# A change to a kernel

A Trainium2 kernel in Tile for eight cores. Each change is traced through the code before it is run; then its result is given, and at the end why.

## The inputs

From the reference program:

~~~python
D_MODEL = 1024
BATCH = 1
SEQ = 512
DEPTH = 1
DEC_BATCH = 1
DEC_SEQ = 1024
PAST_LEN = 128
GRID_W = 64
N_Q_HEADS = 16
N_KV_HEADS = 4
HEAD_DIM = 64
Q_BLOCK = 128
ROPE_THETA = 10000.0
AXIS_DIM = HEAD_DIM // 2
Q_WIDTH = N_Q_HEADS * HEAD_DIM
KV_WIDTH = N_KV_HEADS * HEAD_DIM
SSM_WIDTH = 512
SSM_GROUP = 16
N_SSM_GROUPS = SSM_WIDTH // SSM_GROUP
SSM_STATE = 64
N_DIRECTIONS = 2
STEP_MIN = 1e-3
STEP_MAX = 1e-1
D_FF = 4 * D_MODEL
EPS = 1e-6
IN_WIDTH = Q_WIDTH + 2 * KV_WIDTH + SSM_WIDTH + 2 * D_MODEL
SPLIT_POINTS = (
    Q_WIDTH,
    Q_WIDTH + KV_WIDTH,
    Q_WIDTH + 2 * KV_WIDTH,
    Q_WIDTH + 2 * KV_WIDTH + SSM_WIDTH,
    Q_WIDTH + 2 * KV_WIDTH + SSM_WIDTH + D_MODEL,
)
kernel_name = "hybrid_gated_s5_axial_gqa_encoder"
~~~

The reference program's inputs, by name, type and shape, before any split over the cores:

~~~text
x_prompt: bfloat16 [1, 512, 1024]
x_sample: bfloat16 [1, 1024, 1024]
norm_mix: bfloat16 [1, 1024]
w_in: bfloat16 [1, 1024, 4096]
q_norm: bfloat16 [1, 64]
k_norm: bfloat16 [1, 64]
w_attn_proj: bfloat16 [1, 1024, 1024]
ssm_lambda_re: bfloat16 [1, 2, 32, 64]
ssm_lambda_im: bfloat16 [1, 2, 32, 64]
ssm_log_step: bfloat16 [1, 2, 32]
ssm_b_re: bfloat16 [1, 2, 32, 64, 16]
ssm_b_im: bfloat16 [1, 2, 32, 64, 16]
ssm_c_re: bfloat16 [1, 2, 32, 16, 64]
ssm_c_im: bfloat16 [1, 2, 32, 16, 64]
ssm_d: bfloat16 [1, 512]
w_glu_a: bfloat16 [1, 512, 1024]
w_glu_b: bfloat16 [1, 512, 1024]
w_out: bfloat16 [1, 1024, 1024]
norm_mlp: bfloat16 [1, 1024]
w_ff1: bfloat16 [1, 1024, 4096]
w_ff2: bfloat16 [1, 4096, 1024]
~~~

## The kernel

This version passes the check below. Parts that the changes do not touch are left out, as marked.

~~~python
import numpy as np
import ml_dtypes
import concourse.bass as bass
from concourse import mybir
from concourse.alu_op_type import AluOpType as A
ACT = mybir.ActivationFunctionType
BF = mybir.dt.bfloat16
F32 = mybir.dt.float32
FH = mybir.dt.float16
AX = mybir.AxisListType.X
PI = float(np.pi)
TWO_PI = float(2 * np.pi)
# ... lines 13 to 27 left out
def _tables():
    p = np.arange(128)
    tok = np.zeros((128, 12), np.int64)
# ... lines 31 to 34 left out
    inv = 10000.0 ** (-np.arange(0, 32, 2, dtype=np.float64) / 32)
    ang = np.concatenate([(tok // 64)[..., None] * inv, (tok % 64)[..., None] * inv], -1)
    rope = np.concatenate([np.cos(ang).reshape(128, -1), np.sin(ang).reshape(128, -1)], 1).astype(np.float16)
    mag = np.zeros((128, 19))
    an = np.zeros((128, 19))
    for i in range(10):
        mag[:64, i] = an[:64, i] = min(i, 8)
        mag[64:, i] = an[64:, i] = min(9 - i, 8)
    for t in range(8):
# ... lines 44 to 53 stand in the diff
    par = np.stack([np.arange(128) % 2 == 0, np.arange(128) % 2 == 1], 1).astype(np.float64)
    bfc = np.concatenate([ident, 2 * ident, np.ones((128, 128)), id16, par, np.tile(np.eye(128)[:, :16], (1, 8))], 1).astype(ml_dtypes.bfloat16)
    return rope, small, bfc
def kernel(tc, ins, outs):
    nc = tc.nc
    V, S, G, T = nc.vector, nc.scalar, nc.gpsimd, nc.tensor
    rope_np, small_np, bfc_np = _tables()
    rope_d = nc.inline_tensor(rope_np, name="c_rope")
    small_d = nc.inline_tensor(small_np, name="c_small")
    bfc_d = nc.inline_tensor(bfc_np, name="c_bf")
    pid = nc.sync.partition_id()
    taup = (pid % 2) * 4 + pid // 2
    def dump(name, ap):
        if DBG:
            d = nc.dram_tensor("dbg_" + name, list(ap.shape), ap.dtype)
            nc.sync.dma_start(out=d[:], in_=ap)
    w_in = ins["w_in"][0].rearrange("(k p) f -> p k f", p=128)
    x_s = ins["x_sample"][0].rearrange("(n t) d -> n t d", t=8)
    x_p = ins["x_prompt"][0].rearrange("(n t) d -> n t d", t=8)
    from contextlib import ExitStack
    es = ExitStack()
    es.enter_context(tc.manual_schedule())
    keep = es.enter_context(tc.sbuf_pool(name="keep", bufs=1))
# ... lines 77 to 84 left out
        return pb.tile([128, 1024], dt, name="psb")
    ab = ExitStack()
    pool = ab.enter_context(tc.sbuf_pool(name="ab", bufs=1))
    pw = ab.enter_context(tc.sbuf_pool(name="abw", bufs=2))
    qs = ExitStack()
    qp = qs.enter_context(tc.sbuf_pool(name="qp", bufs=1))
    pq3 = qs.enter_context(tc.sbuf_pool(name="pq3", bufs=3))
    wq = qp.tile([128, 8, 320], BF, name="wq")
    gT = keep.tile([128, 16], BF, name="gT")
# ... lines 94 to 100 stand in the diff
    dcol = pool.tile([16, 4], BF, name="dcol")
    gqk = pool.tile([128, 128], BF, name="gqk")
    rp = pool.tile([128, 2, 12, 32], FH, name="rp")
    xTt = [wts.tile([128, 4096], BF, name="w") for _ in range(3)]
    xTv = [t[:].rearrange("p (t k n) -> p t k n", t=4, k=8) for t in xTt]
    x_pt = ins["x_prompt"][0].rearrange("(p j) d -> p j d", j=4)
    xo_s = keep.tile([128, 1024], BF, name="xo_s")
    xo_p = keep.tile([128, 1024], BF, name="xo_p")
    ncd = es.enter_context(nc.allow_non_contiguous_dma(reason="parameter columns"))
    nc.sync.dma_start(out=wq[:, :, 0:128], in_=w_in[:, :, bass.ds(pid * 128, 128)])
    nc.sync.dma_start(out=wq[:, :, 128:192], in_=w_in[:, :, bass.ds((pid // 2) * 64 + 1024, 64)])
    nc.sync.dma_start(out=wq[:, :, 192:256], in_=w_in[:, :, bass.ds((pid // 2) * 64 + 1280, 64)])
    nc.sync.dma_start(out=wq[:, :, 256:320], in_=w_in[:, :, bass.ds(pid * 64 + 1536, 64)])
    nc.scalar.dma_start(out=rp[:], in_=rope_d[:].rearrange("p (a t d) -> p a t d", a=2, t=12))
    nc.scalar.dma_start(out=gqk[:, 0:64], in_=ins["q_norm"][0].partition_broadcast(128))
    nc.scalar.dma_start(out=gqk[:, 64:128], in_=ins["k_norm"][0].partition_broadcast(128))
    S.preload_act_table_set("natural_log_exp_and_others")
    for j in range(4):
        nc.sync.dma_start_transpose(out=xTv[2][:, j], in_=x_pt[:, j, :])
    for t in range(8):
        nc.sync.dma_start_transpose(out=xTv[t // 4][:, t % 4], in_=x_s[:, t, :])
        if t == 3:
            nc.sync.dma_start(out=xo_s[:], in_=x_s[:, bass.ds(pid, 1), :])
            nc.sync.dma_start(out=xo_p[:], in_=x_p[:, bass.ds(taup, 1), :].broadcast_to([64, 2, 1024]))
    nc.gpsimd.dma_start(out=gT[:, 0:8], in_=ins["norm_mix"][0].rearrange("(k p) -> p k", p=128))
    for d in range(2):
        r = slice(64 * d, 64 * d + 64)
        nc.gpsimd.dma_start(out=prm[r, 8:12], in_=ins["ssm_log_step"][0, d].partition_broadcast(64))
        nc.gpsimd.dma_start(out=prm[r, 4:8], in_=ins["ssm_lambda_im"][0, d].rearrange("g p -> p g"))
        nc.gpsimd.dma_start(out=prm[r, 0:4], in_=ins["ssm_lambda_re"][0, d].rearrange("g p -> p g"))
    nc.gpsimd.dma_start(out=sm[:], in_=small_d[:])
    nc.gpsimd.dma_start(out=cb[:], in_=bfc_d[:])
    for d in range(2):
        r = slice(64 * d, 64 * d + 64)
        nc.gpsimd.dma_start(out=bri[r, 0], in_=ins["ssm_b_re"][0, d].rearrange("g p c -> p g c"))
        nc.gpsimd.dma_start(out=bri[r, 1], in_=ins["ssm_b_im"][0, d].rearrange("g p c -> p g c"))
    for a, nm in enumerate(("ssm_c_re", "ssm_c_im")):
# ... lines 138 to 144 left out
    OT = keep.tile([128, 8, 192], BF, name="OT")
# ... lines 146 to 149 left out
    parf = pool.tile([128, 2], F32, name="parf")
    G.tensor_copy(out=idenh[:], in_=ident)
    idenh = idenh[:]
    G.tensor_copy(out=parf[:], in_=par)
    Va = pool.tile([128, 12, 65], BF, name="Va")
    kTa = pool.tile([65, 12, 128], FH, name="kTa")
    G.memset(Va[:, :, 64:65], 1.0)
    G.memset(kTa[64:65], 1.0)
# ... lines 158 to 163 stand in the diff
    tq2 = pool.tile([128, 2, 4], F32, name="tq2")
    th, th8 = tt2[:, 0], tt2[:, 1]
    NP = 19
    mag = pool.tile([128, 4, NP], F32, name="mag")
# ... lines 168 to 174 stand in the diff
    V.tensor_copy(out=grow[:, 0, 1], in_=gqk[:, 64:128])
    gs0 = grow[:, 0].rearrange("p h (a b) -> p (h a) b", b=2)
    gs1 = grow[:, 1].rearrange("p h (a b) -> p (h a) b", b=2)
    V.tensor_scalar_mul(out=gs1[:, :, 0], in0=gs0[:, :, 1], scalar1=-1.0)
    V.tensor_copy(out=gs1[:, :, 1], in_=gs0[:, :, 0])
    CS = [qp.tile([128, 12, 192], FH, name=f"CS{a}") for a in range(2)]
    for a in range(2):
        if a == 1:
            V.tensor_copy(out=gTf[:, 0:8], in_=gT[:, 0:8])
            for k in range(8):
                if k in (0, 2, 3, 5, 6):
                    V.tensor_scalar_mul(out=wqs[:, k, :], in0=wq[:, k, :], scalar1=gTf[:, k:k + 1])
                else:
                    S.activation(out=wqs[:, k, :], in_=wq[:, k, :], func=ACT.Copy, scale=gTf[:, k:k + 1])
        for h, c in ((0, 0), (1, 2)):
            V.tensor_tensor(out=CS[a][:, :, 64 * c:64 * c + 64].rearrange("p t (d b) -> p t d b", b=2),
                            in0=rp[:, a].unsqueeze(3).broadcast_to([128, 12, 32, 2]),
                            in1=grow[:, a, h].rearrange("p (d b) -> p d b", b=2).unsqueeze(1).broadcast_to([128, 12, 32, 2]), op=A.mult)
        G.tensor_copy(out=CS[a][:, :, 64:128], in_=CS[a][:, :, 0:64])
    V.tensor_copy(out=pf[:], in_=prm[:])
    lre, lim = pf[:, 0:4], pf[:, 4:8]
    S.activation(out=step[:], in_=pf[:, 8:12], func=ACT.Exp)
    def wrap(t, q):
        M = 12582912.0
        V.tensor_scalar(out=q, in0=t, scalar1=1.0 / TWO_PI, scalar2=M, op0=A.mult, op1=A.add)
        V.tensor_scalar(out=q, in0=q, scalar1=M, scalar2=-TWO_PI, op0=A.subtract, op1=A.mult)
        V.tensor_tensor(out=t, in0=q, in1=t, op=A.add)
    def bg(ap):
        return ap.unsqueeze(1).broadcast_to([128, 4, NP])
    V.tensor_mul(out=re1[:], in0=lre, in1=step[:])
    V.tensor_mul(out=th, in0=lim, in1=step[:])
    V.tensor_scalar(out=th8, in0=th, scalar1=8.0, scalar2=None, op0=A.mult)
    wrap(tt2[:], tq2[:])
    V.tensor_tensor(out=mag[:], in0=bg(e_m), in1=re1[:].unsqueeze(2).broadcast_to([128, 4, NP]), op=A.mult)
    V.tensor_tensor(out=ang[:, 1], in0=bg(e_a), in1=th.unsqueeze(2).broadcast_to([128, 4, NP]), op=A.mult)
    V.tensor_scalar(out=ang[:, 0], in0=ang[:, 1], scalar1=PI / 2, scalar2=None, op0=A.add)
    wrap(ang[:], anq[:])
# ... lines 212 to 218 stand in the diff
    bb = pool.tile([128, 2, 4, 16], F32, name="bb")
    G.tensor_tensor(out=t1, in0=lre, in1=lre, op=A.mult)
# ... lines 221 to 230 stand in the diff
        junk = pw.tile([128, 1024], BF, name="junk")
        S.activation(out=junk[:], in_=xo_s[:], func=ACT.Square, accum_out=ssq[:, 0:1])
        junk2 = pw.tile([128, 1024], BF, name="junk")
        S.activation(out=junk2[:], in_=xo_p[:], func=ACT.Square, accum_out=ssq[:, 1:2])
        G.tensor_scalar(out=ssq[:], in0=ssq[:], scalar1=1.0 / 1024, scalar2=EPS, op0=A.mult, op1=A.add)
        S.activation(out=rsx[:], in_=ssq[:], func=ACT.Ln)
        S.activation(out=rsx[:], in_=rsx[:], func=ACT.Exp, scale=-0.5)
    def own_norm():
        xn_s = pw.tile([128, 1024], FH, name="junk")
        S.activation(out=xn_s[:], in_=xo_s[:], func=ACT.Copy, scale=rsx[:, 0:1])
        xn_p = pw.tile([128, 1024], FH, name="junk")
        S.activation(out=xn_p[:], in_=xo_p[:], func=ACT.Copy, scale=rsx[:, 1:2])
        return xn_s, xn_p
    def own_t(xn_s, xn_p):
        gmix = gTf[:, 0:8]
        pt = PBH(FH)
        for k in range(8):
            T.transpose(out=pt[:, k * 128:(k + 1) * 128], in_=xn_s[:, k * 128:(k + 1) * 128], identity=idenh)
        pt2 = PBH(FH)
        for k in range(8):
            T.transpose(out=pt2[:, k * 128:(k + 1) * 128], in_=xn_p[:, k * 128:(k + 1) * 128], identity=idenh)
        V.tensor_tensor(out=xn_own[:, :, 0:128], in0=pt[:].rearrange("p (k n) -> p k n", k=8),
                        in1=gmix.unsqueeze(2).broadcast_to([128, 8, 128]), op=A.mult)
        V.tensor_tensor(out=xn_own[:, :, 128:192], in0=pt2[:].rearrange("p (k n h) -> p k n h", k=8, h=2)[:, :, :, 0],
                        in1=gmix.unsqueeze(2).broadcast_to([128, 8, 64]), op=A.mult)
    def wtile(src):
        t = wts.tile([128, 4096], BF, name="w")
        return t[:].rearrange("p (k f) -> p k f", k=src.shape[1]), src
    def wload(ts, after=None):
        tv, src = ts
        i = nc.sync.dma_start(out=tv, in_=src)
# ... lines 262 to 265 left out
    def wload2(src, after=None):
        return wload(wtile(src), after)
    def gates(i, mm, defer=False):
        ps = PB()
        for m2 in range(2):
            m = 2 * mm + m2
            for k in range(8):
                T.matmul(ps[:, m2 * 192:(m2 + 1) * 192], lhsT=wg[i][:, k, m * 128:(m + 1) * 128], rhs=xn_own[:, k, :],
                         start=(k == 0), stop=(k == 7))
        dst = tA if i < 2 else tS
        m0 = (i % 2) * 4 + 2 * mm
        if defer:
            return lambda: S.activation(out=dst[:, m0:m0 + 2, :], in_=ps[:, 0:384].rearrange("p (a b) -> p a b", a=2), func=ACT.Tanh, scale=0.5)
        S.activation(out=dst[:, m0:m0 + 2, :], in_=ps[:, 0:384].rearrange("p (a b) -> p a b", a=2), func=ACT.Tanh, scale=0.5)
# ... lines 280 to 291 left out
    def qkvu(pair):
        ps = PA()
        for i in range(2):
            t = 2 * pair + i
            for k in range(8):
                T.matmul(ps[:, i, 0:320], lhsT=xTv[t // 4][:, t % 4, k, :], rhs=wqs[:, k, :], start=(k == 0), stop=(k == 7))
        t0 = 2 * pair
        ts = slice(t0, t0 + 2)
        qk = ps[:, :, 0:192]
        qf = pq3.tile([128, 2, 192], F32, name="qf")
        S.activation(out=qf[:], in_=qk, func=ACT.Copy)
        sq = pq3.tile([128, 2, 192], FH, name="sq")
        S.activation(out=sq[:], in_=qk, func=ACT.Square, scale=0.125)
        S.activation(out=vu[:, ts], in_=ps[:, :, 192:320], func=ACT.Copy)
        b_ = pq3.tile([128, 2, 192], F32, name="b_")
        bbuf[pair] = b_
        G.tensor_tensor(out=b_[:].rearrange("p t (a b) -> p t a b", b=2),
                        in0=qf[:].rearrange("p t (a b) -> p t a b", b=2)[:, :, :, ::-1],
                        in1=CS[1][:, ts, :].rearrange("p t (a b) -> p t a b", b=2), op=A.mult)
        V.tensor_tensor(out=a_all(t0), in0=qf[:], in1=CS[0][:, ts, :], op=A.mult)
        V.tensor_reduce(out=rqk[:, ts], in_=sq[:].rearrange("p t (h d) -> p t h d", h=3), axis=AX, op=A.add)
    def qkadd(pair):
        a_ = a_all(2 * pair)
        V.tensor_tensor(out=a_, in0=a_, in1=bbuf[pair][:], op=A.add)
# ... lines 316 to 318 left out
    bbr = scrw[:, 0:1024].rearrange("p (a g f) -> p a g f", a=2, g=4)
    WB = scrw[:, 1024:2048].rearrange("p (a g t c) -> p a g t c", a=2, g=4, t=8)
    Kx = scrw[:, 2048:3008].rearrange("p (g f) -> p g f", g=4)
    def wb_bar():
        G.tensor_tensor(out=bb[:, 0], in0=fr.unsqueeze(2).broadcast_to([128, 4, 16]), in1=bri[:, 0], op=A.mult)
        u1 = Gs[:, 0, 0:1, 0:64].rearrange("p o (g c) -> p (o g) c", g=4)
        u2 = Gs[:, 0, 1:2, 0:64].rearrange("p o (g c) -> p (o g) c", g=4)
        G.tensor_tensor(out=u1, in0=fi.unsqueeze(2).broadcast_to([128, 4, 16]), in1=bri[:, 1], op=A.mult)
        G.tensor_tensor(out=bb[:, 0], in0=bb[:, 0], in1=u1, op=A.subtract)
        G.tensor_tensor(out=bb[:, 1], in0=fr.unsqueeze(2).broadcast_to([128, 4, 16]), in1=bri[:, 1], op=A.mult)
        G.tensor_tensor(out=u2, in0=fi.unsqueeze(2).broadcast_to([128, 4, 16]), in1=bri[:, 0], op=A.mult)
        G.tensor_tensor(out=bb[:, 1], in0=bb[:, 1], in1=u2, op=A.add)
        for a in range(2):
            G.tensor_copy(out=bbr[:, a].rearrange("p g (t c) -> p g t c", t=8), in_=bb[:, a].unsqueeze(2).broadcast_to([128, 4, 8, 16]))
    def wb_mul():
        sh = [128, 4, 8, 16]
        br, bi = (bb[:, a].unsqueeze(2).broadcast_to(sh) for a in range(2))
        pr, pi = (P[:, a, :, 10:18].unsqueeze(3).broadcast_to(sh) for a in range(2))
        wt_ = [qp.tile([128, 4, 8, 16], F32, name=f"wt{i}") for i in range(2)]
        G.tensor_tensor(out=wt_[0][:], in0=pr, in1=br, op=A.mult)
        G.tensor_tensor(out=wt_[1][:], in0=pi, in1=bi, op=A.mult)
        G.tensor_tensor(out=WB[:, 0], in0=wt_[0][:], in1=wt_[1][:], op=A.subtract)
        G.tensor_tensor(out=wt_[0][:], in0=pr, in1=bi, op=A.mult)
        G.tensor_tensor(out=wt_[1][:], in0=pi, in1=br, op=A.mult)
        G.tensor_tensor(out=WB[:, 1], in0=wt_[0][:], in1=wt_[1][:], op=A.add)
    def b_bar():
        for a in range(2):
            G.tensor_tensor(out=P[:, a], in0=P[:, a], in1=mag[:], op=A.mult)
        G.tensor_scalar(out=nr, in0=P[:, 0, :, 18], scalar1=-1.0, scalar2=None, op0=A.add)
        G.tensor_copy(out=ni, in_=P[:, 1, :, 18])
        G.tensor_tensor(out=t1, in0=nr, in1=lre, op=A.mult)
        G.tensor_tensor(out=t2, in0=ni, in1=lim, op=A.mult)
        G.tensor_tensor(out=t1, in0=t1, in1=t2, op=A.add)
        G.tensor_tensor(out=fr, in0=t1, in1=den, op=A.mult)
        G.tensor_tensor(out=t1, in0=ni, in1=lre, op=A.mult)
        G.tensor_tensor(out=t2, in0=nr, in1=lim, op=A.mult)
        G.tensor_tensor(out=t1, in0=t1, in1=t2, op=A.subtract)
        G.tensor_tensor(out=fi, in0=t1, in1=den, op=A.mult)
# ... lines 357 to 367 stand in the diff
    msx = pool.tile([128, 12], F32, name="msx")
    rs = pool.tile([128, 12], F32, name="rs")
# ... lines 370 to 378 stand in the diff
        i0 = cc.remote_dma_broadcast_einops(rsall[:], ssq[:], remote_sem=r0, repeat="R p f -> S p R f")
        qkvu(1)
        qkadd(0)
        qkvu(2)
        qkadd(1)
# ... lines 384 to 392 stand in the diff
    V.tensor_scalar_mul(out=tq[:], in0=rpr[:, :, 0], scalar1=parf[:, 0:1])
    lastx = V.scalar_tensor_tensor(out=msx[:, 8:12], in0=rpr[:, :, 1], scalar=parf[:, 1:2], in1=tq[:], op0=A.mult, op1=A.add)
    wg[1], wg[2] = wload(wg[1], lastx), wload(wg[2])
    wg.append(wload(wtile(w_in[:, :, 3584:4096])))
# ... lines 397 to 409 stand in the diff
            T.transpose(out=pc[:, a * 64:(a + 1) * 64], in_=cn[:, a, :], identity=ident[0:64, 0:64])
        pd = PB()
        T.matmul(pd[:, 0:4], lhsT=rep[0:16, :], rhs=dcol[:], start=True, stop=True)
        S.activation(out=cT[:].rearrange("p a g c -> p (a g c)"), in_=pc[:, 0:128], func=ACT.Copy)
        S.activation(out=dpp[:], in_=pd[:, 0:4], func=ACT.Copy)
    def zmul():
        G.tensor_copy(out=gTf[:, 8:16], in_=gT[:, 8:16])
# ... lines 417 to 429 stand in the diff
    def uscale(t0, nt):
        ts = slice(t0, t0 + nt)
        u = vu[:, ts, 64:128].rearrange("p t (g c) -> p g t c", g=4)
        rb = rs[:, ts].unsqueeze(1).unsqueeze(3).broadcast_to([128, 4, nt, 16])
        if t0 < 8:
            G.tensor_tensor(out=Us[:], in0=u, in1=rb, op=A.mult)
        else:
            for i in range(2):
                G.tensor_tensor(out=Up[:, :, i], in0=u, in1=rb, op=A.mult)
    def qkfin(t):
        tt = slice(t, t + 2)
        V.tensor_tensor(out=kr[:, tt, 0, :], in0=a_all(t)[:, :, 128:192],
                        in1=rqk[:, tt, 2:3].broadcast_to([128, 2, 64]), op=A.mult)
        V.tensor_tensor(out=qab[:, tt, :].rearrange("p t (h d) -> p t h d", h=2),
                        in0=a_all(t)[:, :, 0:128].rearrange("p t (h d) -> p t h d", h=2),
                        in1=rqk[:, tt, 0:2].unsqueeze(3).broadcast_to([128, 2, 2, 64]), op=A.mult)
        G.tensor_copy(out=kr[:, tt, 1, :], in_=kr[:, tt, 0, :])
        G.tensor_copy(out=qr65[:, tt, :, 0:64], in_=qab[:, tt, :].rearrange("p t (h d) -> p t h d", h=2))
    kT2 = pool.tile([128, 12, 128], FH, name="kT2")
    qT2 = pool.tile([128, 12, 128], FH, name="qT2")
    def qkT(t0, nt):
        p1 = PBH(FH)
        p2 = PBH(FH)
        for i in range(nt):
            T.transpose(out=p1[:, i * 128:(i + 1) * 128], in_=kr[:, t0 + i].rearrange("p a d -> p (a d)"), identity=idenh)
        for i in range(nt):
            T.transpose(out=p2[:, i * 128:(i + 1) * 128], in_=qab[:, t0 + i], identity=idenh)
        S.activation(out=qT2[:, t0:t0 + nt].rearrange("p t n -> p (t n)"), in_=p2[:, 0:nt * 128], func=ACT.Copy)
        V.tensor_copy(out=kT2[:, t0:t0 + nt].rearrange("p t n -> p (t n)"), in_=p1[:, 0:nt * 128])
        G.tensor_copy(out=kTa[0:64, t0:t0 + nt], in_=kT2[0:64, t0:t0 + nt])
    o_sb = qab
    def smax(t, kt0, nkt):
        if nkt == 4:
            ps = PA()
            for h in range(2):
                r = slice(64 * h, 64 * h + 64)
                T.matmul(ps[:, h, :], lhsT=qT2[r, t, :], rhs=kT2[r, kt0:kt0 + 4].rearrange("p t n -> p (t n)"), start=True, stop=True)
            V.tensor_reduce(out=qr65[:, t, :, 64], in_=ps[:], axis=AX, op=A.max, negate=True)
        else:
            pp = [PA(), PA()]
            for c in range(2):
                for h in range(2):
                    r = slice(64 * h, 64 * h + 64)
                    T.matmul(pp[h][:, c, :], lhsT=qT2[r, t, :],
# ... lines 474 to 476 left out
    class Att:
        def __init__(self, t0, kt0, nkt):
            self.t0, self.kt0, self.nkt = t0, kt0, nkt
        def qta(self, h):
            p1 = PBH(FH)
            for i in range(4):
                T.transpose(out=p1[0:65, i * 128:(i + 1) * 128], in_=qr65[:, self.t0 + i, h, :], identity=idenh)
            q = pw.tile([65, 512], FH, name=f"qTa{h}")
            S.activation(out=q[:], in_=p1[0:65, 0:512], func=ACT.Copy)
            return q
        def tr(self):
            self.q = [self.qta(h) for h in range(2)]
            self.PT = [None, None]
        def st(self, h, k0, k1):
            if k0 == 0:
                self.PT[h] = p3.tile([128, 8, 512], BF, name="PT")
            for kt in range(k0, k1):
                ps = PB()
                T.matmul(ps[:], lhsT=kTa[:, self.kt0 + kt, :], rhs=self.q[h][:], start=True, stop=True)
                S.activation(out=self.PT[h][:, kt, :], in_=ps[:], func=ACT.Exp)
        def pv(self, h):
            t0 = self.t0
            po = PB()
            for i in range(4):
                for kt in range(self.nkt):
                    T.matmul(po[:, i * 65:(i + 1) * 65], lhsT=self.PT[h][:, kt, i * 128:(i + 1) * 128], rhs=Va[:, self.kt0 + kt, :],
# ... lines 503 to 505 left out
            V.reciprocal(out=rc[:], in_=po4[:, :, 64])
            V.tensor_tensor(out=o_sb[:, t0:t0 + 4, 64 * h:64 * h + 64], in0=po4[:, :, 0:64],
                            in1=rc[:].unsqueeze(2).broadcast_to([128, 4, 64]), op=A.mult)
        def fin(self):
            t0 = self.t0
            p1 = PBH(FH)
            for i in range(4):
                T.transpose(out=p1[:, i * 128:(i + 1) * 128], in_=o_sb[:, t0 + i, :], identity=idenh)
            if t0 < 8:
                S.activation(out=OT[:, t0:t0 + 4, 0:128], in_=p1[:, 0:512].rearrange("p (s n) -> p s n", s=4), func=ACT.Copy)
            else:
                for h in range(2):
                    S.activation(out=OT[:, h::2, 128:192],
                                 in_=p1[:, 0:512].rearrange("p (j n h) -> p j n h", j=4, h=2)[:, :, :, h], func=ACT.Copy)
    UT = pool.tile([128, 4, 192], BF, name="UT")
# ... lines 521 to 527 stand in the diff
            for a in range(2):
                T.transpose(out=pc[:, (2 * g + a) * 128:(2 * g + a + 1) * 128],
                            in_=WB[:, a, g].rearrange("p t c -> p (t c)"), identity=ident)
        S.activation(out=WBT[:].rearrange("p g a m -> p (g a m)"), in_=pc[:], func=ACT.Copy)
# ... lines 532 to 541 stand in the diff
        S.activation(out=Kx[:, :, 128:240], in_=f4[:, :, 16:128], func=ACT.Copy)
        zz = pool.tile([128, 4, 16], F32, name="zz")
        for g in range(4):
            V.scalar_tensor_tensor(out=zz[:, g], in0=id16, scalar=dpp[:, g:g + 1], in1=f4[:, g, 0:16], op0=A.mult, op1=A.add)
# ... lines 546 to 557 stand in the diff
            T.transpose(out=p1[:, g * 128:(g + 1) * 128], in_=Us[:, g].rearrange("p s c -> p (s c)"), identity=ident)
        for g in range(4):
            T.transpose(out=p1[:, 512 + g * 128:512 + (g + 1) * 128], in_=Up[:, g].rearrange("p a j c -> p (a j c)"), identity=ident)
        S.activation(out=UT[:, :, 0:128], in_=p1[:, 0:512].rearrange("p (g n) -> p g n", g=4), func=ACT.Copy)
        up = p1[:, 512:1024].rearrange("p (g n h) -> p g n h", g=4, h=2)
        S.activation(out=UT[0:64, :, 128:192], in_=up[0:64, :, :, 0], func=ACT.Copy)
        S.activation(out=UT[64:128, :, 128:192], in_=up[64:128, :, :, 1], func=ACT.Copy)
    def ssm_s(gg):
        pss = [PB() for _ in range(2)]
# ... lines 567 to 573 stand in the diff
            m = [Gs[:, 0, 2 * i:2 * i + 2], Gs[:, 1, 2 * i:2 * i + 2]]
            V.tensor_tensor(out=m[0], in0=sv, in1=cph[:, 0, g].unsqueeze(1).broadcast_to([128, 2, 192]), op=A.mult)
            V.tensor_tensor(out=m[1], in0=sv, in1=cph[:, 1, g].unsqueeze(1).broadcast_to([128, 2, 192]), op=A.mult)
            G.tensor_tensor(out=Gd[:, 0, g], in0=m[0][:, 0], in1=m[1][:, 1], op=A.add)
            G.tensor_tensor(out=Gd[:, 1, g], in0=m[0][:, 1], in1=m[1][:, 0], op=A.subtract)
# ... lines 579 to 593 stand in the diff
        G.tensor_tensor(out=x2, in0=Gs[:, 0], in1=cph[:, 1], op=A.mult)
        V.tensor_tensor(out=x3, in0=Gs[:, 1], in1=cph[:, 1], op=A.mult)
        V.tensor_tensor(out=Hs[:, 0], in0=x1, in1=x3, op=A.subtract)
        G.tensor_tensor(out=x4, in0=Gs[:, 1], in1=cph[:, 0], op=A.mult)
        V.tensor_tensor(out=Hs[:, 1], in0=x2, in1=x4, op=A.add)
    def ssm_y():
        for gg in range(2):
            ps = PB()
            for i in range(2):
# ... lines 603 to 613 stand in the diff
    qkT(8, 4)
    smax(8, 8, 4)
    smax(9, 8, 4)
    gates(1, 0)
    qkT(0, 8)
    smax(10, 8, 4)
    smax(11, 8, 4)
    zbuild()
    vscale(8, 4)
    vscale(0, 8)
    b_bar()
# ... lines 625 to 630 stand in the diff
    seg_zero(G, d0)
    qs.close()
# ... lines 633 to 638 stand in the diff
    smax(1, 0, 8)
    aP.st(0, 0, 4)
    wat = [wload2(ins["w_attn_proj"][0].rearrange("(k p) f -> p k f", p=128)[:, :, 512 * i:512 * i + 512]) for i in range(2)]
    wglu = []
    for nm in ("w_glu_a", "w_glu_b"):
        t = wts.tile([128, 4096], BF, name="w")
        tv = t[:].rearrange("p (g f) -> p g f", g=4)
        src = ins[nm][0].rearrange("(r g c) f -> r c g f", r=8, g=4)
        for r in range(8):
            nc.sync.dma_start(out=tv[16 * r:16 * r + 16], in_=src[r])
# ... lines 649 to 656 left out
    aA.tr()
# ... lines 658 to 663 left out
    smax(5, 0, 8)
    aA.st(0, 6, 8)
    ssm_wbt()
    aA.st(1, 0, 2)
    smax(6, 0, 8)
    aA.st(1, 2, 4)
    aA.pv(0)
    aA.st(1, 4, 6)
# ... lines 672 to 683 stand in the diff
    gates(2, 1)
# ... lines 685 to 691 stand in the diff
    ssm_y()
    with tc.collective(replica_groups=GROUP, shared_outs=[yx[:], OTx[:]], sems=2) as cc:
        ry, ro = cc.sems
        i0 = cc.remote_dma_broadcast_einops(yx[:], yT[:], remote_sem=ry, rearrange="R (S c) g n -> S (R c) g n", sizes={"c": 16})
        aB.pv(1)
        aB.fin()
        gates(3, 0)
        gates(3, 1)
        i1 = cc.remote_dma_broadcast_einops(OTx[:], OT[:], remote_sem=ro, rearrange="R p S n -> S p R n")
# ... lines 701 to 704 left out
    dump("M", M[:])
# ... lines 706 to 719 left out
    G.tensor_copy(out=idf[:], in_=ident)
    def v2(ps):
        return ps[:, 0:384].rearrange("p (a b) -> p a b", a=2)
    def mmgroup(ps, m2, wt, m, rhs, nk, last=True):
        for k in range(nk):
            T.matmul(ps[:, m2 * 192:(m2 + 1) * 192], lhsT=wt[:, k, m * 128:(m + 1) * 128], rhs=rhs[:, k, :],
                     start=(k == 0), stop=(last and k == nk - 1))
    tS1 = dp.tile([128, 8, 192], F32, name="tS1")
    G.tensor_scalar(out=tS1[:], in0=tS[:], scalar1=0.5, scalar2=0.5, op0=A.mult, op1=A.add)
    for mm in range(4):
# ... lines 730 to 735 left out
        S.activation(out=tb[:], in_=v2(psb), func=ACT.Tanh, scale=0.5)
        t3 = dw.tile([128, 2, 192], F32, name="t3")
        g3 = V.scalar_tensor_tensor(out=t3[:], in0=tb[:], scalar=1.0, in1=v2(psa), op0=A.add, op1=A.mult)
        glu0 = g3 if mm == 0 else glu0
        V.tensor_tensor(out=tM[:, 2 * mm:2 * mm + 2], in0=tS1[:, 2 * mm:2 * mm + 2], in1=t3[:], op=A.mult)
    for mm in range(4):
# ... lines 742 to 745 left out
        V.scalar_tensor_tensor(out=t4[:], in0=tA[:, 2 * mm:2 * mm + 2], scalar=1.0, in1=v2(ps), op0=A.add, op1=A.mult)
        V.tensor_tensor(out=mT[:, 2 * mm:2 * mm + 2], in0=t4[:], in1=tM[:, 2 * mm:2 * mm + 2], op=A.add)
# ... lines 748 to 751 left out
    for mm in range(4):
        ps = PB()
        for m2 in range(2):
            m = 2 * mm + m2
            mmgroup(ps, m2, wo[mm // 2], m % 4, mT, 8, last=False)
            T.matmul(ps[:, m2 * 192:m2 * 192 + 128], lhsT=xo_s[:, m * 128:(m + 1) * 128], rhs=ident2, start=False, stop=False)
            T.matmul(ps[:, m2 * 192 + 128:m2 * 192 + 192], lhsT=xo_p[:, m * 128:(m + 1) * 128], rhs=ident2[:, 0:128:2], start=False, stop=True)
        ms = slice(2 * mm, 2 * mm + 2)
        S.activation(out=x2[:, ms], in_=v2(ps), func=ACT.Copy, scale=0.5)
        V.scalar_tensor_tensor(out=hT[:, ms], in0=v2(ps), scalar=0.5, in1=gml[:, ms].unsqueeze(2).broadcast_to([128, 2, 192]),
                               op0=A.mult, op1=A.mult)
        G.tensor_tensor(out=x2q[:, ms], in0=x2[:, ms], in1=x2[:, ms], op=A.mult)
# ... lines 764 to 774 left out
    for k in range(8):
        T.matmul(pq[:, 0:192], lhsT=ones, rhs=x2q[:, k, :], start=(k == 0), stop=(k == 7))
    V.tensor_scalar(out=rr[:], in0=pq[:, 0:192], scalar1=1.0 / 1024, scalar2=EPS, op0=A.mult, op1=A.add)
    V.reciprocal(out=rr[:], in_=rr[:])
    pz = PB()
    for m2 in range(2):
        T.matmul(pz[:, m2 * 128:(m2 + 1) * 128], lhsT=x2[:, 6 + m2, 0:128], rhs=idf[:], start=True, stop=True)
    for k in range(8):
        T.matmul(pz[:, 256:257], lhsT=x2q[:, k, 0:128], rhs=ones[:, 0:1], start=(k == 0), stop=(k == 7))
    S.activation(out=x2t[:], in_=pz[:, 0:256], func=ACT.Copy)
    V.tensor_scalar(out=rrt[:], in0=pz[:, 256:257], scalar1=1.0 / 1024, scalar2=EPS, op0=A.mult, op1=A.add)
    V.reciprocal(out=rrt[:], in_=rrt[:])
    out_s = outs[1][0].rearrange("(n t) d -> n t d", t=8)
    out_p = outs[0][0].rearrange("(n h j) d -> n j h d", h=2, j=4)
    def ff2_mm(ps, i, m):
        for k in range(32):
            T.matmul(ps[:, i * 192:(i + 1) * 192], lhsT=w2[m // 2][k // 16][:, k % 16, (m % 2) * 128:(m % 2 + 1) * 128], rhs=rT[:, k, :],
                     start=(k == 0), stop=(k == 31))
    def ff2_out(ps, m, nm):
        t5 = dw.tile([128, nm, 192], F32, name="t5")
        pv = ps[:, 0:192 * nm].rearrange("p (a b) -> p a b", a=nm)
        V.tensor_tensor(out=t5[:], in0=pv, in1=rr[:].unsqueeze(1).broadcast_to([128, nm, 192]), op=A.mult)
        fo = dw.tile([128, nm, 192], BF, name="fo")
        V.tensor_tensor(out=fo[:], in0=t5[:], in1=x2[:, m:m + nm], op=A.add)
        return fo
    def gather2(ys, send_p):
        fs = dw.tile([128, 8, 256], BF, name="fs")
        fp = dw.tile([64, 8, 256], BF, name="fp")
        with tc.collective(replica_groups=GROUP, shared_outs=[fs[:], fp[:]], sems=2) as cc:
            r0, r1_ = cc.sems
            yp = send_p() if callable(send_p) else send_p
            i1 = cc.remote_dma_broadcast_einops(fp[:], yp[:], remote_sem=r1_, repeat="R p f -> S p R f")
            ys = ys() if callable(ys) else ys
            i0 = cc.remote_dma_broadcast_einops(fs[:], ys[:], remote_sem=r0, repeat="R p f -> S p R f")
            cc.wait_inc(r1_, i1, acquire=[fp[:]])
            cc.wait_inc(r0, i0, acquire=[fs[:]])
        return fs, fp
    def store_s(fs, m):
        nc.sync.dma_start(out=out_s[:, :, 128 * m:128 * m + 256], in_=fs[:])
    def store_p(fp, m):
        fpv = fp[:].rearrange("p (j h) f -> p j h f", h=2)
        for h in range(2):
            nc.sync.dma_start(out=out_p[:, :, h, 128 * m:128 * m + 256], in_=fpv[:, :, h, :])
    def ff2_send(fo, m):
        pt = PBH()
        for m2 in range(2):
            T.transpose(out=pt[:, m2 * 128:(m2 + 1) * 128], in_=fo[:, m2, 0:128], identity=ident)
            T.transpose(out=pt[0:64, 256 + m2 * 128:256 + (m2 + 1) * 128], in_=fo[:, m2, 128:192], identity=ident)
        ys = dw.tile([128, 256], BF, name="ys")
        yp = dw.tile([64, 256], BF, name="yp")
        S.activation(out=ys[:], in_=pt[:, 0:256], func=ACT.Copy)
        V.tensor_copy(out=yp[:], in_=pt[0:64, 256:512])
        fs, fp = gather2(ys, yp)
        store_p(fp, m)
# ... lines 829 to 839 left out
    for i in range(2):
        for k in range(32):
            T.matmul(ps[:, i * 64:(i + 1) * 64], lhsT=w2[3][k // 16][:, k % 16, i * 128:(i + 1) * 128], rhs=rT[:, k, 128:192],
# ... lines 843 to 845 left out
    V.tensor_tensor(out=t6[:], in0=ps[:, 0:128].rearrange("p (a b) -> p a b", a=2), in1=rr[:, 128:192].unsqueeze(1).broadcast_to([128, 2, 64]), op=A.mult)
    fo = dw.tile([128, 2, 64], BF, name="fo6")
    V.tensor_tensor(out=fo[:], in0=t6[:], in1=x2[:, 6:8, 128:192], op=A.add)
    for k in range(16):
        T.matmul(ps2[:, 0:256], lhsT=rT[:, k, 0:128], rhs=w2[3][k // 16][:, k % 16, :], start=(k == 0), stop=False)
    pt = PBH()
    for m2 in range(2):
        T.transpose(out=pt[0:64, m2 * 128:(m2 + 1) * 128], in_=fo[:, m2], identity=ident)
    yp = dw.tile([64, 256], BF, name="yp")
    S.activation(out=yp[:], in_=pt[0:64, 0:256], func=ACT.Copy)
    def last_s():
        for k in range(16, 32):
            T.matmul(ps2[:, 0:256], lhsT=rT[:, k, 0:128], rhs=w2[3][k // 16][:, k % 16, :], start=False, stop=(k == 31))
        ys = dw.tile([128, 256], BF, name="ys")
        V.scalar_tensor_tensor(out=ys[:], in0=ps2[:, 0:256], scalar=rrt[:, 0:1], in1=x2t[:], op0=A.mult, op1=A.add)
        return ys
    fs, fp = gather2(last_s, yp)
    store_p(fp, 6)
    store_s(fs, 6)
    es.close()
~~~

## The check

Each version is built for the chip and then run in the instruction-level simulator with its race detector on. The run must end, and the outputs must be finite and agree with the reference within bounds. A version can fail by a data race, a semaphore race, a deadlock, NaN or inf, wrong values, a read of memory that it has not written, or a refusal by the build. The simulator fills memory that was never written with NaN and refuses most reads of bytes that still belong to an earlier tile. Tile gives a tile its slot at its first write; tiles of one tag take their slots in the order in which the code first writes them, while other ready work may be reordered; a deadlock over slots is found when the kernel is built.

## Change 1, to the kernel above

~~~diff
--- before.py
+++ after.py
@@ -44,10 +44,7 @@
         mag[:64, 10 + t], an[:64, 10 + t] = 7 - t, -(t + 1)
         mag[64:, 10 + t], an[64:, 10 + t] = t, t - 8
     mag[:, 18] = an[:, 18] = 1
-    nu = np.zeros((128, 192))
-    n1, n2 = np.arange(128), np.arange(64)
-    nu[:64] = np.concatenate([n1, n2])
-    nu[64:] = np.concatenate([127 - n1, 63 - n2])
+    nu = np.tile(np.arange(128), (128, 1))
     small = np.concatenate([mag, an, nu], 1).astype(np.float32)
     ident = np.eye(128)
     id16 = np.tile(np.eye(16), (8, 1))
@@ -94,7 +91,7 @@
     cb = keep.tile([128, 530], BF, name="cb")
     ident, ident2, ones = cb[:, 0:128], cb[:, 128:256], cb[:, 256:384]
     id16, par, rep = cb[:, 384:400], cb[:, 400:402], cb[:, 402:530]
-    sm = pool.tile([128, 230], F32, name="sm")
+    sm = pool.tile([128, 166], F32, name="sm")
     prm = pool.tile([128, 12], BF, name="prm")
     bri = pool.tile([128, 2, 4, 16], BF, name="bri")
     cn = pool.tile([64, 2, 128], BF, name="cn")
@@ -158,6 +155,7 @@
     Gd = pool.tile([128, 2, 4, 192], F32, name="Gd")
     Gs = pool.tile([128, 2, 4, 192], F32, name="Gs")
     cph = pool.tile([128, 2, 4, 192], F32, name="cph")
+    cb0, cbq = cph[:, :, :, 0:128], Gd[:, :, :, 0:128]
     pf = pool.tile([128, 12], F32, name="pf")
     step, re1, r8 = (pool.tile([128, 4], F32, name=n) for n in ("step", "re1", "r8"))
     tt2 = pool.tile([128, 2, 4], F32, name="tt2")
@@ -168,7 +166,7 @@
     ang = pool.tile([128, 2, 4, NP], F32, name="ang")
     anq = pool.tile([128, 2, 4, NP], F32, name="anq")
     P = pool.tile([128, 2, 4, NP], F32, name="P")
-    e_m, e_a, nu = sm[:, 0:19], sm[:, 19:38], sm[:, 38:230]
+    e_m, e_a, nu = sm[:, 0:19], sm[:, 19:38], sm[:, 38:166]
     wqs = qp.tile([128, 8, 320], FH, name="wqs")
     grow = pool.tile([128, 2, 2, 64], F32, name="grow")
     V.tensor_scalar_mul(out=grow[:, 0, 0], in0=gqk[:, 0:64], scalar1=0.125)
@@ -212,7 +210,7 @@
     S.activation(out=mag[:], in_=mag[:], func=ACT.Exp)
     S.activation(out=r8[:], in_=re1[:], func=ACT.Exp, scale=8.0)
     for g in range(4):
-        S.activation(out=cph[:, 1, g], in_=nu, func=ACT.Copy, scale=tt2[:, 1, g:g + 1])
+        S.activation(out=cb0[:, 1, g], in_=nu, func=ACT.Copy, scale=tt2[:, 1, g:g + 1])
     sc = pool.tile([128, 8, 4], F32, name="sc")
     nr, ni, den, t1, t2, fr, fi = (sc[:, i] for i in range(7))
     d0 = pool.tile([128, 4, 192], F32, name="d0")
@@ -221,10 +219,8 @@
     G.tensor_tensor(out=t2, in0=lim, in1=lim, op=A.mult)
     G.tensor_tensor(out=den, in0=t1, in1=t2, op=A.add)
     def seg_zero(eng, t):
-        eng.memset(t[0:64, :, 127:128], 0.0)
-        eng.memset(t[0:64, :, 191:192], 0.0)
-        eng.memset(t[64:128, :, 0:1], 0.0)
-        eng.memset(t[64:128, :, 128:129], 0.0)
+        eng.memset(t[:, :, 127:128], 0.0)
+        eng.memset(t[:, :, 191:192], 0.0)
     ssq = pool.tile([128, 2], F32, name="ssq")
     rsx = pool.tile([128, 2], F32, name="rsx")
     def own_sq():
@@ -357,11 +353,12 @@
     qkvu(4)
     qkvu(5)
     qkadd(4)
-    V.tensor_scalar(out=cph[:, 0], in0=cph[:, 1], scalar1=PI / 2, scalar2=None, op0=A.add)
+    V.tensor_scalar(out=cb0[:, 0], in0=cb0[:, 1], scalar1=PI / 2, scalar2=None, op0=A.add)
     qkvu(0)
     qkadd(5)
     own_sq()
-    wrap(cph[:], Gd[:])
+    for a in range(2):
+        wrap(cb0[:, a], cbq[:, a])
     rsall = pool.tile([128, 8, 2], F32, name="rsall")
     for i in (2, 0, 1):
         G.tensor_copy(out=rsall[:, 2 * i:2 * i + 2, :], in_=xTv[i][:, :, 0, 0:1].rearrange("p (a b) o -> p a (b o)", b=2))
@@ -370,9 +367,11 @@
     rpr = rsall[:, :, 1].rearrange("p (j h) -> p j h", h=2)
     tq = pool.tile([128, 4], F32, name="tq")
     cT = pool.tile([128, 2, 4, 16], FH, name="cT")
-    Z = pool.tile([128, 1, 4, 10, 16], BF, name="Z")
-    Zn = pool.tile([128, 4, 10, 16], BF, name="Zn")
+    Zp = [pool.tile([128, 2, 4, 10, 16], BF, name=f"Zp{d}") for d in range(2)]
+    npi = pool.tile([128, 4, 10], F32, name="npi")
     dpp = pool.tile([128, 4], F32, name="dpp")
+    G.memset(Zp[0][64:128], 0.0)
+    G.memset(Zp[1][0:64], 0.0)
     zt = [pool.tile([128, 4, 10, 16], F32, name=f"zt{i}") for i in range(2)]
     with tc.collective(replica_groups=GROUP, shared_outs=[rsall[:]], sems=1) as cc:
         (r0,) = cc.sems
@@ -384,9 +383,6 @@
         xno = own_norm()
         qkvu(3)
         own_t(*xno)
-        qkadd(2)
-        V.reciprocal(out=den, in_=den)
-        qkadd(3)
         g00, g01 = gates(0, 0, True), gates(0, 1, True)
         cc.wait_inc(r0, i0, acquire=[rsall[:]])
     V.tensor_copy(out=msx[:, 0:8], in_=rsall[:, :, 0])
@@ -397,13 +393,15 @@
     S.activation(out=rs[:], in_=msx[:], func=ACT.Ln)
     S.activation(out=rs[:], in_=rs[:], func=ACT.Exp, scale=-0.5)
     V.scalar_tensor_tensor(out=rqk[:], in0=msx[:].unsqueeze(2).broadcast_to([128, 12, 3]), scalar=EPS, in1=rqk[:], op0=A.mult, op1=A.add)
+    qkadd(2)
+    qkadd(3)
+    V.reciprocal(out=den, in_=den)
     S.activation(out=rqk[:], in_=rqk[:], func=ACT.Ln)
     S.activation(out=rqk[:], in_=rqk[:], func=ACT.Exp, scale=-0.5)
     S.preload_act_table_set("silu_and_others")
     g00()
     g01()
     S.activation(out=P[:], in_=ang[:], func=ACT.Sin, scale=1 - 2e-5)
-    S.activation(out=cph[:], in_=cph[:], func=ACT.Sin, scale=1 - 2e-5)
     def zbuild():
         pc = PBH()
         for a in range(2):
@@ -417,13 +415,13 @@
         sh = [128, 4, 10, 16]
         pr, pi = (P[:, a, :, 0:10].unsqueeze(3).broadcast_to(sh) for a in range(2))
         cr, ci = (cT[:, a].unsqueeze(2).broadcast_to(sh) for a in range(2))
-        G.tensor_tensor(out=zt[0][:], in0=pi, in1=cr, op=A.mult)
-        G.tensor_tensor(out=zt[1][:], in0=pr, in1=ci, op=A.mult)
-        G.tensor_tensor(out=zt[0][:], in0=zt[0][:], in1=zt[1][:], op=A.add)
-        G.tensor_scalar(out=Zn[:], in0=zt[0][:], scalar1=-1.0, scalar2=None, op0=A.mult)
-        G.tensor_tensor(out=zt[0][:], in0=pr, in1=cr, op=A.mult)
-        G.tensor_tensor(out=zt[1][:], in0=pi, in1=ci, op=A.mult)
-        G.tensor_tensor(out=Z[:, 0], in0=zt[0][:], in1=zt[1][:], op=A.subtract)
+        G.tensor_scalar(out=npi[:], in0=P[:, 1, :, 0:10], scalar1=-1.0, scalar2=None, op0=A.mult)
+        for a, (p0, c0, p1, c1) in ((1, (npi[:].unsqueeze(3).broadcast_to(sh), cr, pr, ci)), (0, (pr, cr, pi, ci))):
+            G.tensor_tensor(out=zt[0][:], in0=p0, in1=c0, op=A.mult)
+            G.tensor_tensor(out=zt[1][:], in0=p1, in1=c1, op=A.mult)
+            for d in range(2):
+                r = slice(64 * d, 64 * d + 64)
+                G.tensor_tensor(out=Zp[d][r, a], in0=zt[0][r], in1=zt[1][r], op=A.subtract)
     def vscale(t0, nt):
         ts = slice(t0, t0 + nt)
         G.tensor_tensor(out=Va[:, ts, 0:64], in0=vu[:, ts, 0:64], in1=rs[:, ts].unsqueeze(2).broadcast_to([128, nt, 64]), op=A.mult)
@@ -521,7 +519,6 @@
     Hs = pool.tile([128, 2, 4, 192], BF, name="Hs")
     WBT = pool.tile([128, 4, 2, 128], BF, name="WBT")
     M = pool.tile([128, 4, 128], BF, name="M")
-    MP = pool.tile([128, 3, 4, 4, 2, 16], BF, name="MP")
     def ssm_wbt():
         pc = PBH()
         for g in range(4):
@@ -532,10 +529,10 @@
     def ssm_m():
         pf_, pb_ = PB(), PB()
         for g in range(4):
-            for a, z in enumerate((Z[:, 0], Zn)):
-                T.matmul(pf_[:, 128 * g:128 * g + 128], lhsT=bbr[0:64, a, g], rhs=z[0:64, g, 0:8].rearrange("p t c -> p (t c)"),
+            for a in range(2):
+                T.matmul(pf_[:, 128 * g:128 * g + 128], lhsT=bbr[0:64, a, g], rhs=Zp[0][0:64, a, g, 0:8].rearrange("p t c -> p (t c)"),
                          start=(a == 0), stop=(a == 1))
-                T.matmul(pb_[:, 128 * g:128 * g + 128], lhsT=bbr[64:128, a, g], rhs=z[64:128, g, 2:10].rearrange("p t c -> p (t c)"),
+                T.matmul(pb_[:, 128 * g:128 * g + 128], lhsT=bbr[64:128, a, g], rhs=Zp[1][64:128, a, g, 2:10].rearrange("p t c -> p (t c)"),
                          start=(a == 0), stop=(a == 1))
         f4, b4 = pf_[:].rearrange("p (g f) -> p g f", g=4), pb_[:].rearrange("p (g f) -> p g f", g=4)
         S.activation(out=Kx[:, :, 0:112], in_=b4[:, :, 0:112], func=ACT.Copy)
@@ -546,12 +543,6 @@
         V.tensor_tensor(out=Kx[:, :, 112:128], in0=zz[:], in1=b4[:, :, 112:128], op=A.add)
         for t in range(8):
             nc.sync.dma_start(out=M[16 * t:16 * t + 16], in_=Kx[16 * t:16 * t + 16, :, 16 * (7 - t):16 * (7 - t) + 128])
-    def ssm_mp():
-        for g in range(4):
-            for a, src in enumerate((M[:, g].rearrange("p (h j c) -> p j h c", h=2, j=4),
-                                     Z[:, 0, g, 1:9].rearrange("p (h j) c -> p j h c", h=2),
-                                     Zn[:, g, 1:9].rearrange("p (h j) c -> p j h c", h=2))):
-                G.tensor_copy(out=MP[:, a, g], in_=src)
     def ssm_u():
         p1 = PBH()
         for g in range(4):
@@ -567,7 +558,10 @@
         for i in range(2):
             g = 2 * gg + i
             for a in range(2):
-                T.matmul(pss[i][:, a * 192:(a + 1) * 192], lhsT=WBT[:, g, a, :], rhs=UT[:, g, :], start=True, stop=True)
+                o = 192 * a
+                T.matmul(pss[i][0:64, o:o + 192], lhsT=WBT[:, g, a, 0:64], rhs=UT[:, g, :], start=True, stop=True)
+                T.matmul(pss[i][64:128, o:o + 128], lhsT=WBT[:, g, a, 64:128], rhs=UT[:, g, 127::-1], start=True, stop=True)
+                T.matmul(pss[i][64:128, o + 128:o + 192], lhsT=WBT[:, g, a, 64:128], rhs=UT[:, g, 191:127:-1], start=True, stop=True)
         for i in range(2):
             g = 2 * gg + i
             sv = pss[i][:, 0:384].rearrange("p (a n) -> p a n", a=2)
@@ -579,15 +573,12 @@
     def ssm_scan():
         for a in range(2):
             seg_zero(G, Gd[:, a])
-            G.memset(Gs[0:64, a, 0, 0:1], 0.0)
-            G.memset(Gs[64:128, a, 3, 191:192], 0.0)
+            G.memset(Gs[:, a, 0, 0:1], 0.0)
         dz = d0[:].rearrange("p g n -> p (g n)")
         for a in range(2):
             gi = Gd[:, a].rearrange("p g n -> p (g n)")
             go = Gs[:, a].rearrange("p g n -> p (g n)")
-            V.tensor_tensor_scan(out=go[0:64, 1:768], data0=dz[0:64, 0:767], data1=gi[0:64, 0:767], initial=0.0, op0=A.mult, op1=A.add)
-            V.tensor_tensor_scan(out=go[64:128, 0:767][:, ::-1], data0=dz[64:128, 1:768][:, ::-1],
-                                 data1=gi[64:128, 1:768][:, ::-1], initial=0.0, op0=A.mult, op1=A.add)
+            V.tensor_tensor_scan(out=go[:, 1:768], data0=dz[:, 0:767], data1=gi[:, 0:767], initial=0.0, op0=A.mult, op1=A.add)
     def ssm_h():
         x1, x2, x3, x4 = Gd[:, 0], Gd[:, 1], d0[:], pool.tile([128, 4, 192], F32, name="x4")[:]
         V.tensor_tensor(out=x1, in0=Gs[:, 0], in1=cph[:, 0], op=A.mult)
@@ -603,11 +594,16 @@
                 g = 2 * gg + i
                 o = ps[:, i * 192:i * 192 + 128]
                 T.matmul(o, lhsT=M[:, g], rhs=UT[:, g, 0:128], start=True, stop=False)
-                T.matmul(o, lhsT=Z[:, 0, g, 1:9].rearrange("p t c -> p (t c)"), rhs=Hs[:, 0, g, 0:128], start=False, stop=False)
-                T.matmul(o, lhsT=Zn[:, g, 1:9].rearrange("p t c -> p (t c)"), rhs=Hs[:, 1, g, 0:128], start=False, stop=True)
+                for a in range(2):
+                    for d, n in ((0, slice(0, 128)), (1, slice(127, None, -1))):
+                        T.matmul(o, lhsT=Zp[d][:, a, g, 1:9].rearrange("p t c -> p (t c)"), rhs=Hs[:, a, g, n], start=False,
+                                 stop=(a == 1 and d == 1))
                 o = ps[:, i * 192 + 128:i * 192 + 192]
-                for a, src in enumerate((UT[:, g, 128:192], Hs[:, 0, g, 128:192], Hs[:, 1, g, 128:192])):
-                    T.matmul(o, lhsT=MP[:, a, g].rearrange("p j h c -> p (j h c)"), rhs=src, start=(a == 0), stop=(a == 2))
+                T.matmul(o, lhsT=M[:, g].rearrange("p (h j c) -> p j h c", h=2, j=4), rhs=UT[:, g, 128:192], start=True, stop=False)
+                for a in range(2):
+                    for d, n in ((0, slice(128, 192)), (1, slice(191, 127, -1))):
+                        T.matmul(o, lhsT=Zp[d][:, a, g, 1:9].rearrange("p (h j) c -> p j h c", h=2), rhs=Hs[:, a, g, n], start=False,
+                                 stop=(a == 1 and d == 1))
             S.activation(out=yT[:, 2 * gg:2 * gg + 2, :], in_=ps[:, 0:384].rearrange("p (g n) -> p g n", g=2), func=ACT.Gelu_apprx_tanh)
     for t in (8, 10, 0, 2, 4, 6):
         qkfin(t)
@@ -625,6 +621,8 @@
     wb_bar()
     uscale(8, 4)
     uscale(0, 8)
+    for a in range(2):
+        G.tensor_copy(out=cph[:, a, :, 128:192], in_=cph[:, a, :, 0:64])
     wb_mul()
     zmul()
     G.tensor_copy(out=d0[:], in_=r8[:].unsqueeze(2).broadcast_to([128, 4, 192]))
@@ -633,6 +631,8 @@
     p3 = ab.enter_context(tc.sbuf_pool(name="abp", bufs=3, reuse_waits="tile"))
     aP, aA, aB = Att(8, 8, 4), Att(0, 0, 8), Att(4, 0, 8)
     gates(1, 1)
+    for a in range(2):
+        S.activation(out=cb0[:, a], in_=cb0[:, a], func=ACT.Sin, scale=1 - 2e-5)
     S.preload_act_table_set("exp_and_others")
     smax(0, 0, 8)
     aP.tr()
@@ -672,12 +672,12 @@
     ssm_s(0)
     smax(7, 0, 8)
     aA.st(1, 6, 8)
+    ssm_m()
     aA.pv(1)
+    gates(2, 0)
+    aB.tr()
     ssm_s(1)
-    aB.tr()
-    gates(2, 0)
     aB.st(0, 0, 3)
-    ssm_m()
     ssm_scan()
     aB.st(0, 3, 6)
     aA.fin()
@@ -685,7 +685,6 @@
     aB.st(0, 6, 8)
     aB.st(1, 0, 3)
     ssm_h()
-    ssm_mp()
     aB.pv(0)
     aB.st(1, 3, 8)
     S.preload_act_table_set("gelu_apprx_tanh_and_others")
~~~

### Trace

1. Hunks in order.
- `nu` becomes `np.tile(np.arange(128), (128, 1))`, so `small` is 19+19+128 = 166 columns; `sm` becomes [128, 166].
- `cb0` is `cph[..., 0:128]`, `cbq` is `Gd[..., 0:128]`; the `nu` slice is 38:166.
- The `ACT.Copy` angle loop writes `cb0[:, 1, g]`; `seg_zero` clears columns 127 and 191 on all partitions.
- The PI/2 add and `wrap` run on `cb0`, `wrap` once per `a`.
- `Z`, `Zn` are replaced by `Zp[0..1]`, plus `npi` and two memsets.
- `qkadd(2)`, `qkadd(3)` and the reciprocal of `den` move after the collective.
- The Sin over all of `cph` is removed.
- `zmul` writes `Zp`; `MP` and `ssm_mp` go; `ssm_m` reads `Zp`.
- `ssm_s` uses three matmuls per `a` with reversed `UT`; `ssm_scan` is one forward scan per `a`; `ssm_y` has reversed `Hs` reads and 3-D free patterns for `lhsT`.
- A GpSimd copy of `cph[:, a, :, 0:64]` into 128:192 comes after `uscale(0, 8)`; a Sin over `cb0` comes after `gates(1, 1)`.
- `ssm_m`, `gates(2, 0)` and `aB.tr()` are reordered.

2. Constants. `e_m` is 0:19, `e_a` 19:38, `nu` 38:166: 128 columns, matching `cb0[:, 1, g]` of [128, 128]. The tile and the inline tensor both have 166 columns, so the DMA shapes agree.

3. Does one `nu` serve both directions? Before, partitions 64–127 held 127−n and, for the second segment, 63−n. Now the backward half is kept in j = 127−n, respectively j = 63−n. In that order the count is j itself: 0..127, then 0..63. The second segment therefore needs exactly the table values of columns 0:64, which is what the copy into 128:192 is for. The mathematics holds if the copy takes finished sines and cosines.

4. Angles in order. `S.activation(out=cb0[:, 1, g], in_=nu, ..., scale=tt2[:, 1, g:g + 1])` writes θ8·n in 0:128. `cb0[:, 0]` gets that plus π/2. `wrap(cb0[:, a], cbq[:, a])` writes q first, so the scratch in `Gd` is never read unwritten; shapes are [128, 4, 128] on both sides. After this, columns 0:128 hold wrapped angles and 128:192 have no writer yet.

5. Next writer of `cph`: the old `S.activation(out=cph[:], in_=cph[:], func=ACT.Sin, ...)` after the P Sin is deleted. In code order the next is, after `uscale(0, 8)`, `G.tensor_copy(out=cph[:, a, :, 128:192], in_=cph[:, a, :, 0:64])`. Only afterwards, past `wb_mul()`, `zmul()`, `qs.close()` and `gates(1, 1)`, stands `S.activation(out=cb0[:, a], in_=cb0[:, a], func=ACT.Sin, ...)`.
Does the Sin reach 128:192? Its operand is `cb0`, columns 0:128 only. Could the Sin run ahead of the copy? It overwrites columns 0:64 that the copy reads, so the dependency tracker holds the later writer behind the earlier reader. Hence the copy always takes raw wrapped angles, and no printed line puts them through Sin.

6. Effect by numbers. At n = 0 the cosine row in column 0 becomes sin(π/2) ≈ 1, while column 128 keeps π/2 ≈ 1.571. At n = 1 with θ8 = 2.0, column 129 should be (cos, sin) = (−0.416, 0.909). It instead holds the wrap of 3.571, −2.712, and 2.0. All are finite, within ±π.
`ssm_s` multiplies `sv` by `cph[:, 0, g]` and `cph[:, 1, g]` over all 192 columns, and `ssm_h` multiplies `Gs` by them again. So the rotation is wrong on the way in and on the way out for columns 128:192, the prompt segment. Where m = 0 and n = 0 alone matter, the error already exceeds a factor 1.5 per rotation. The sample columns 0:128 are right.

7. Could something else repair 128:192? The printed lines after the copy only read columns 128:192 of `cph`. The omitted lines are unchanged by the diff, and the old code needed no such step since the Sin covered all of `cph`. No printed line closes the question.

8. Reversed inputs. `UT[:, g, 127::-1]` gives elements 127..0, 128 of them; `191:127:-1` gives 191..128, 64 of them. Outputs are `pss[i][64:128, o:o+128]` and `o+128:o+192`; for a = 1, o = 192, ending at 384 of 512 fp32, one bank. Each matmul has start=True and stop=True, so clearing bits over the bank does no harm: `first_mm` clears bits and leaves data, as the Trainium skill's PSUM page states, and nothing accumulates later onto those columns.

9. Scan. `Gs[:, a, 0, 0:1]` is zeroed and `go[:, 1:768]` comes from indices 0..766. At data index 127, `d0` and `Gd` are both 0, so output 128 is 0: a fresh segment. At 191 the next `g` starts from 0. The last output index is 767. All 768 columns are written; both halves now run in the same direction, matching j order.

10. `Zp`. a = 1: npi·cr − pr·ci = −(pi·cr + pr·ci), the old `Zn`. a = 0: pr·cr − pi·ci, the old `Z`. The d = 0 write covers partitions 0–63, d = 1 covers 64–127, and the memsets fill the other halves. The K = 128 contraction in `ssm_y` thus sees no unwritten byte. `slice(127, None, -1)` restores n order for the backward half.

11. `lhsT=M[:, g].rearrange("p (h j c) -> p j h c", ...)` has three free dims 4·2·16 = 128 columns. The old code copied it to a contiguous `MP`. An operand is a start plus step/count pairs in a 4-D layout, says the SBUF page of the Trainium skill, and partitions stay in dim 0, so three free dims fit the encoding. Whether the builder's matmul takes an unflattened stationary operand is not settled by a printed line; this leaves a small risk of refusal.

12. Moves. `qkadd(2)` and `qkadd(3)` use `bbuf` slots; no `qkvu` follows them, so no fourth `b_` waits on a slot. `den` is inverted before `b_bar` reads it. `ssm_m` needs `Zp`, `dpp`, `bbr`: `zmul`, `zbuild` and `wb_bar` precede it. Its two `PB` tiles are both read by the copies within the function. `Zp` (5120 B) and `npi` (160 B) replace `Z`, `Zn` and `MP` (1280 + 1280 + 3072 B), so space shrinks.

13. Weighing. The certain fault is the copy of angles before Sin with the Sin limited to `cb0`; it holds on every schedule, orders cleanly and stays finite. The inter-chunk state term of all prompt outputs should come out wrong by order one. A refusal over the 3-D stationary pattern is only possible, and a loose bound could hide the error but is unlikely to. Forecast: the run should end with finite but wrong prompt values.

Verdict before the run: it gives wrong values (chance of passing: 6 in 100).

### Result

The version was refused by the build.

~~~text
AssertionError: matmul: the stationary operand (lhsT) lowers to [[512, 128], [16, 4], [64, 2], [1, 16]], which must be a [K, M] pattern with exactly one free dimension (got 4 dims including the partition dim); slice or rearrange lhsT so its free dims merge (the compiler back end: "RHS AP can only have one free dimension")
~~~

## Trying a fix

The refused pattern is `lhsT=M[:, g].rearrange("p (h j c) -> p j h c", ...)`: [512, 128] is the partition dim of `M`, then j steps 16 four times, h steps 64 twice, c steps 1 sixteen times. These dims cannot merge into one. Change 1 set this off by deleting `MP` and `ssm_mp`, whose copies were contiguous; step 11 left the point open. The prompt read of `Zp` has the same slip. This repair supplies five contiguous j, h, c copies per g. The first 2560 columns of `scrw` serve without new space: `WB` is last read in `ssm_wbt`, `bbr` and `Kx` in `ssm_m`. Steps 5 and 6 found a second fault, angles copied before the Sin over `cb0`; the copy therefore moves behind that Sin.

~~~diff
--- before.py
+++ after.py
@@ -544,4 +544,11 @@
         for t in range(8):
             nc.sync.dma_start(out=M[16 * t:16 * t + 16], in_=Kx[16 * t:16 * t + 16, :, 16 * (7 - t):16 * (7 - t) + 128])
+    MP = scrw[:, 0:2560].rearrange("p (q g j h c) -> p q g j h c", q=5, g=4, j=4, h=2)
+    def ssm_mp():
+        for g in range(4):
+            G.tensor_copy(out=MP[:, 0, g], in_=M[:, g].rearrange("p (h j c) -> p j h c", h=2, j=4))
+            for a in range(2):
+                for d in range(2):
+                    G.tensor_copy(out=MP[:, 1 + 2 * a + d, g], in_=Zp[d][:, a, g, 1:9].rearrange("p (h j) c -> p j h c", h=2))
     def ssm_u():
         p1 = PBH()
@@ -600,8 +607,8 @@
                                  stop=(a == 1 and d == 1))
                 o = ps[:, i * 192 + 128:i * 192 + 192]
-                T.matmul(o, lhsT=M[:, g].rearrange("p (h j c) -> p j h c", h=2, j=4), rhs=UT[:, g, 128:192], start=True, stop=False)
+                T.matmul(o, lhsT=MP[:, 0, g].rearrange("p j h c -> p (j h c)"), rhs=UT[:, g, 128:192], start=True, stop=False)
                 for a in range(2):
                     for d, n in ((0, slice(128, 192)), (1, slice(191, 127, -1))):
-                        T.matmul(o, lhsT=Zp[d][:, a, g, 1:9].rearrange("p (h j) c -> p j h c", h=2), rhs=Hs[:, a, g, n], start=False,
+                        T.matmul(o, lhsT=MP[:, 1 + 2 * a + d, g].rearrange("p j h c -> p (j h c)"), rhs=Hs[:, a, g, n], start=False,
                                  stop=(a == 1 and d == 1))
             S.activation(out=yT[:, 2 * gg:2 * gg + 2, :], in_=ps[:, 0:384].rearrange("p (g n) -> p g n", g=2), func=ACT.Gelu_apprx_tanh)
@@ -622,6 +629,4 @@
     uscale(8, 4)
     uscale(0, 8)
-    for a in range(2):
-        G.tensor_copy(out=cph[:, a, :, 128:192], in_=cph[:, a, :, 0:64])
     wb_mul()
     zmul()
@@ -634,4 +639,5 @@
     for a in range(2):
         S.activation(out=cb0[:, a], in_=cb0[:, a], func=ACT.Sin, scale=1 - 2e-5)
+        G.tensor_copy(out=cph[:, a, :, 128:192], in_=cph[:, a, :, 0:64])
     S.preload_act_table_set("exp_and_others")
     smax(0, 0, 8)
@@ -686,4 +692,5 @@
     aB.st(1, 0, 3)
     ssm_h()
+    ssm_mp()
     aB.pv(0)
     aB.st(1, 3, 8)
~~~

Every stationary operand now merges to 128 contiguous columns, and columns 128:192 of `cph` receive finished sines and cosines. The five copies fill 5·4·128 = 2560 columns, so no space is added. The new risk is the longer life of `scrw`, whose allocation is left out; no printed weight load stands between `ssm_m` and `ssm_y`, so a slot deadlock is unlikely. A further fault hidden by the refusal remains possible. A pass is more likely than not. Chance of passing: 77 in 100.

The patched version passed the check.

The run confirms that the patched version builds and passes the check; it was not run on a chip. The patch cures the refusal. "Every stationary operand now merges to 128 contiguous columns" is false: `WBT[:, g, a, 0:64]` has 64. It gives up the direct reads in the prompt part of `ssm_y`, with 20 GpSimd copies. Nothing printed shows all uses of `scrw`; a separate `MP` tile was another place. The moved `cph` copy was not tested alone.

## Why change 1 failed

The rule comes from the message: lhsT must have exactly one free dimension. Two neighbouring free dims, each of a count above 1, merge only where the outer step equals the inner count times the inner step. Here c spans 16·1, which is the step of j, and j spans 4·16, which is the step of h; they would merge only with h outside j, and the view puts j outside.

Before the change, `ssm_mp` wrote the permuted weights into `MP`, whose `"p j h c -> p (j h c)"` view is contiguous.

On a chip. The build refuses this version, so no program exists and nothing reaches a chip.

The trace in hindsight. Step 11 reached the line and then let it go: "three free dims fit the encoding" and "this leaves a small risk of refusal". It took the SBUF page's general 4-D operand layout as if it covered a stationary operand, and step 13 ranked the refusal as only possible. A build refusal comes before any run, so it outranked wrong values. The printed code pointed to it: the removed `MP` and `ssm_mp` served to make that permuted view contiguous, and the lhsT views of `Zp` in the sample part of `ssm_y` are flattened with `"p t c -> p (t c)"`.

Steps 4 to 7 name a second fault, the copy of `cph[:, a, :, 0:64]` standing before the Sin on `cb0`. It follows from the printed order, but no run tested it alone. The patched version does not have it: the copy now stands after the Sin in the same loop.

To carry over. When a change drops a staging copy and feeds a permuted view straight to a matmul as `lhsT`, write out its step and count pairs and check that the free dims merge into one; a 4-D layout allowed for operands in general does not settle it.
